# A change to a kernel

A Trainium2 kernel in Tile. Each change is traced through the code before it is run; then its result is given, and at the end why.

## The inputs

From the reference program:

~~~python
D_MODEL = 2048
BATCH = 1
SEQ = 256
DEPTH = 2
N_A_LAYERS = DEPTH // 2
N_B_LAYERS = DEPTH - N_A_LAYERS
MEM_LEN = 256
MEM_HEADS = 4
MEM_HEAD_DIM = 128
MEM_WIDTH = MEM_HEADS * MEM_HEAD_DIM
MIX_WIDTH = D_MODEL
POOL_WIDTH = MIX_WIDTH - MEM_WIDTH
POOL_WINDOWS = (2, 4, 8, 16)
N_POOL_GROUPS = len(POOL_WINDOWS)
POOL_GROUP = POOL_WIDTH // N_POOL_GROUPS
DIFF_HEAD_DIM = 64
DIFF_V_DIM = 2 * DIFF_HEAD_DIM
DIFF_HEADS = POOL_WIDTH // DIFF_V_DIM
DIFF_QK_WIDTH = DIFF_HEADS * DIFF_HEAD_DIM
DIFF_V_WIDTH = DIFF_HEADS * DIFF_V_DIM
KV_WIDTH = 2 * DIFF_QK_WIDTH + DIFF_V_WIDTH
ROPE_THETA = 500000.0
ROPE_DIM = DIFF_HEAD_DIM // 4
D_FF = 4 * D_MODEL
Q_BLOCK = 128
EPS = 1e-6
NEG_INF = -1e30
kernel_name = 'yoco_pool_diffattn_memory_hybrid'
_drawn_inputs = setup_inputs
def setup_inputs(seed: int = 0) -> dict:
    key = jax.random.key(seed)
    ks = jax.random.split(key, 20)
    f32 = jnp.float32
    def nrm(k, shape, scale):
        return jax.random.normal(k, shape, f32) * scale
    def gain(k, shape, noise=0.02):
        return 1.0 + noise * jax.random.normal(k, shape, f32)
    return {
        'x': nrm(ks[0], (BATCH, SEQ, D_MODEL), 1.0),
        'mem': nrm(ks[1], (BATCH, MEM_LEN, D_MODEL), 1.0),
        'mix_norm': gain(ks[2], (DEPTH, D_MODEL)),
        'w_in': nrm(ks[3], (DEPTH, D_MODEL, MIX_WIDTH), D_MODEL ** -0.5),
        'w_out': nrm(ks[4], (DEPTH, MIX_WIDTH, D_MODEL), 0.5 * MIX_WIDTH ** -0.5),
        'mem_norm': gain(ks[5], (DEPTH, D_MODEL)),
        'w_mem_kv': nrm(ks[6], (DEPTH, D_MODEL, 2 * MEM_WIDTH), D_MODEL ** -0.5),
        'mem_q_norm': gain(ks[7], (DEPTH, MEM_HEAD_DIM)),
        'mem_k_norm': gain(ks[8], (DEPTH, MEM_HEAD_DIM)),
        'ffn_norm': gain(ks[9], (DEPTH, D_MODEL)),
        'w_ff1': nrm(ks[10], (DEPTH, D_MODEL, D_FF), D_MODEL ** -0.5),
        'w_ff2': nrm(ks[11], (DEPTH, D_FF, D_MODEL), 0.5 * D_FF ** -0.5),
        'pool_w': nrm(ks[12], (N_A_LAYERS, N_POOL_GROUPS, POOL_GROUP, POOL_GROUP), POOL_GROUP ** -0.5),
        'pool_scale': gain(ks[13], (N_A_LAYERS, POOL_WIDTH), 0.1),
        'kv_norm': gain(ks[14], (D_MODEL,)),
        'w_kv': nrm(ks[15], (D_MODEL, KV_WIDTH), D_MODEL ** -0.5),
        'k_norm': gain(ks[16], (DIFF_HEAD_DIM,)),
        'q_norm': gain(ks[17], (N_B_LAYERS, DIFF_HEAD_DIM)),
        'diff_lambda': nrm(ks[18], (N_B_LAYERS, 4, DIFF_HEAD_DIM), 0.1),
        'subln_norm': gain(ks[19], (N_B_LAYERS, DIFF_V_DIM)),
    }
def setup_inputs(seed=0):
    import zlib
    import numpy as np
    out = dict(_drawn_inputs(seed))
    spreads = {}
    factors = {'mix_norm': 6.318,
     'mem_norm': 8.0,
     'mem_q_norm': 8.0,
     'mem_k_norm': 8.0,
     'ffn_norm': 3.539,
     'kv_norm': 8.0,
     'k_norm': 8.0,
     'q_norm': 8.0,
     'subln_norm': 8.0}
    for name, (base, spread) in spreads.items():
        noise = np.random.default_rng([zlib.crc32(name.encode()), seed]).standard_normal(out[name].shape)
        drawn = base * np.exp(spread * noise) if base else spread * noise
        out[name] = __import__('jax').numpy.asarray(drawn.astype(out[name].dtype))
    for name, factor in factors.items():
        out[name] = (out[name] * factor).astype(out[name].dtype)
    return out
~~~

## The kernel

This version passes the check below. Parts that the changes do not touch are left out, as marked.

~~~python
import math
from contextlib import ExitStack
import numpy as np
import concourse.bass as bass
import concourse.tile as tile
from concourse import mybir
from concourse._compat import with_exitstack
F32 = mybir.dt.float32
F32R = mybir.dt.float32r
BF16 = mybir.dt.bfloat16
AF = mybir.ActivationFunctionType
ALU = mybir.AluOpType
AX = mybir.AxisListType
PSUM = bass.MemoryType.PSUM
P = 128
T = 256
NK = 16
HEADS = 12
EPS = 1e-6
LAM_INIT = 0.8 - 0.6 * math.exp(-0.3)
NH = 725
# ... lines 22 to 28 stand in the diff
G_PS, G_MQ, G_MK, G_QN, G_KN, G_SUB = 112, 124, 126, 128, 129, 130
G_QR, G_KR = 131, 163
NPAR = 195
C_ID, C_MASK, C_COS, C_SIN, C_INV = 0, 128, 256, 288, 320
NCST = 336
NLAM = 256
WIN = (2, 4, 8, 16)
# ... lines 36 to 42 left out
class Plan:
    def __init__(self):
        self.entries = []
        self.npos = 0
        self.jobs = []
        self.slabs = []
        self.whole = set()
    def close(self):
        prep = []
        for job in self.jobs:
            if job[0] == "N" and job[1] // 2 in self.whole:
                if job[1] % 2:
                    continue
# ... lines 56 to 58 left out
            prep.append(job)
        self.prep = prep
        self.where = {job: i for i, job in enumerate(prep)}
        self.loads = []
        self.need = {}
        for p in prep:
            if p[0] == "K":
                self.loads += [("S", p[1], 0), ("S", p[1], 1)]
            elif p[0] == "N" and p[1] % 2 == 0:
                self.loads.append(("N", p[1] // 2))
            elif p[0] == "R":
                self.loads.append(("N", p[1]))
            self.need[p] = len(self.loads) - 1
        rows = sorted(self.loads, key=lambda r: r[0] == "N" and 8 * r[1] + 8 > self.npos)
        self.row = {r: h for h, r in enumerate(rows)}
        of = {}
        pos = 0
        for what in self.entries:
            of.setdefault(pos // 8, []).append(what)
            pos += what[4]
        self.order = []
        for r in rows:
            self.order += of[r[1]] if r[0] == "N" else self.slabs[r[1]][r[2]]
class Feed:
    def __init__(self, tc, wst, wpool, rows, plan, dry):
        self.tc, self.nc, self.wst, self.wpool, self.rows = tc, tc.nc, wst, wpool, rows
        self.plan, self.dry = plan, dry
# ... lines 86 to 88 left out
        self.raw = {}
# ... lines 90 to 92 left out
        if not dry:
            self.hi = wpool.tile([P, SLOTS * 512], F32R, name="hi_ring")
            self.lo = wpool.tile([P, SLOTS * 512], F32R, name="lo_ring")
            self.busy = [False] * (SLOTS + 2)
            self.at = 0
    def load(self, upto):
        while self.lp < min(upto, len(self.plan.loads)):
# ... lines 100 to 102 left out
            if r[0] == "N":
                n = min(1024, (self.plan.npos - 8 * r[1]) * P)
                t = self.wpool.tile([P, 1024], F32, tag="raw", bufs=RAWS, name=f"raw{h}")
            else:
                t = self.rows.tile([P, 1024], F32, tag="rows", bufs=3, name=f"slab{h}")
# ... lines 108 to 129 left out
        self.at = a + n
        return a
    def _split(self, job, src, n):
# ... lines 133 to 135 left out
        if a < SLOTS:
            hi, lo = self.hi[:, a * 512 : (a + n) * 512], self.lo[:, a * 512 : (a + n) * 512]
        else:
            c = (a - SLOTS) * 512
            hi, lo = (self.extra[:, b + c : b + c + n * 512] for b in (0, 1024))
# ... lines 141 to 146 left out
    def _prepare(self, p):
        sub, add = self.nc.vector.tensor_sub, self.nc.vector.tensor_add
# ... lines 149 to 169 left out
        if p[2] == 0:
            sub(t, t, ra[:, 512:1024])
        if p[2] == 2:
            two = rb.rearrange("p (a c) -> p a c", a=2)
            add(two, t.unsqueeze(1).to_broadcast([P, 2, 512]), two)
# ... lines 175 to 177 left out
    def fill(self, job):
        i = self.plan.where[job]
        while self.pp < min(i + 1 + AHEAD, len(self.plan.prep)):
            if not self._prepare(self.plan.prep[self.pp]):
                assert self.pp > i
                break
            self.pp += 1
    def free(self, job):
        for i in self.split.pop(job)[2]:
            self.busy[i] = False
    def skip(self, what):
        if self.dry:
            self.plan.entries.append(what)
        self.pos += what[4]
    def quad(self, what):
        job = ("N", self.pos // 4)
        if self.dry:
            self.plan.entries.append(what)
            if self.pos % 4 == 0:
                self.plan.jobs.append(job)
                if self.rows_whole:
                    self.plan.whole.add(self.pos // 8)
            return Nothing(), Nothing()
        if self.pos // 8 in self.plan.whole:
# ... lines 202 to 209 left out
    def block(self, what):
        hi, lo = self.quad(what)
        s = slice(self.pos % 4 * P, self.pos % 4 * P + P)
        return hi[:, s], lo[:, s]
    def used(self, n=1):
        self.pos += n
        if self.dry:
            self.plan.npos = self.pos
        elif (self.pos - 1) // 8 in self.plan.whole:
            if self.pos % 8 == 0:
                self.free(("R", self.pos // 8 - 1))
        elif self.pos % 4 == 0:
            self.free(("N", self.pos // 4 - 1))
    def slab(self, rows):
        if self.dry:
            self.plan.slabs.append(rows)
        self.slab_no += 1
        return self.slab_no - 1
    def job(self, n, j):
        job = ("S", n, j)
        if self.dry:
            self.plan.jobs.append(job)
            return Nothing(), Nothing()
        self.fill(job)
        return self.split[job][:2]
# ... lines 235 to 259 stand in the diff
    def __getitem__(self, key):
        p, k, *rest = key
        n = NK // 2
        if isinstance(k, slice):
            h = k.start // n
            k = slice(k.start - n * h, k.stop - n * h)
        else:
            h, k = divmod(k, n)
        return self.parts[h][(p, k, *rest)]
@with_exitstack
def trunk(ctx: ExitStack, tc: tile.TileContext, *args):
# ... lines 271 to 274 left out
    program(ctx, tc, plan, False, *args)
    return plan.order
def program(ctx, tc, plan, dry, xT, memT, par, lam, cst, wst, yT):
    nc = tc.nc
    cp = ctx.enter_context(tc.tile_pool(name="cp", bufs=1))
    sp = ctx.enter_context(tc.tile_pool(name="sp", bufs=1))
    wp = ctx.enter_context(tc.tile_pool(name="wp", bufs=1))
# ... lines 282 to 287 stand in the diff
    pend = {}
    now = [0]
    def at(d, fn, rank=0):
        pend.setdefault(now[0] + d, []).append((rank, fn))
    def tick():
        now[0] += 1
        for _, fn in sorted(pend.pop(now[0], []), key=lambda r: r[0]):
            fn()
    def flush():
        while pend:
# ... lines 298 to 300 left out
    def bk(tag, name, shape=(P, 512)):
        return pp.tile(list(shape), F32, tag=tag, bufs=1, name=name)
    turnm = [0]
    def mmt(name):
        turnm[0] += 1
        return bk(f"m{(turnm[0] - 1) % 3}", name)
    def stt(out, a, s, b, op0, op1, **kw):
        nc.vector.scalar_tensor_tensor(out=out, in0=a, scalar=s, in1=b, op0=op0, op1=op1, **kw)
    param = cp.tile([P, NPAR], F32, name="param")
    const = cp.tile([P, NCST - P], F32, name="const")
    def in_halves(name):
        return Halves(
            [sp.tile([P, NK // 2, 512], F32R, tag=f"S2{i}", name=f"{name}{i}") for i in "ab"]
        )
    memraw = sp.tile([P, NK, T], F32, tag="S1", name="memraw")
    resid = sp.tile([P, NK, T], F32, name="resid")
    gmem = cp.tile([P, NK], F32, name="gmem")
    nc.scalar.dma_start(gmem, par[:, G_MEM : G_MEM + NK])
    def load_mem(k, n):
        nc.sync.dma_start(memraw[:, k : k + n, :], memT[:, k : k + n, :])
    def load_x(k, n):
        nc.sync.dma_start(resid[:, k : k + n, :], xT[:, k : k + n, :])
    load_mem(0, 1)
    if not dry:
        feed.load(1)
    load_mem(1, 1)
    if not dry:
        feed.load(2)
    load_mem(2, 2)
    if not dry:
# ... lines 331 to 333 left out
    if not dry:
        feed.load(4)
    load_mem(5, 2)
    ident = const[:, C_ID : C_ID + P]
# ... lines 338 to 348 left out
    for _ in range(9):
# ... lines 350 to 352 left out
    def rsqrt(out, mean):
# ... lines 354 to 356 left out
        nc.scalar.activation(h, l, AF.Exp, bias=lnc, scale=-0.5)
# ... lines 358 to 360 left out
        stt(t2, mean, EPS, t, ALU.add, ALU.mult)
        stt(out, t2, 3.0 * CN * CN, h, ALU.subtract, ALU.mult, reverse0=True)
    def rough(lns, n):
        w = [cp.tile([P, 16], F32, tag="w8", bufs=8, name="rc")[:, :n] for _ in range(2)]
        for c, v, kw in lns:
            nc.scalar.activation(w[0][:, c], v, AF.Ln, **kw)
        nc.scalar.activation(w[1], w[0], AF.Exp, bias=lnc, scale=-0.5)
        return w[1]
    def rsqrt_cols(out, v, h=None):
        n = v.shape[-1]
        if h is None:
            h = rough([(slice(0, n), v, {})], n)
        w = [cp.tile([P, 16], F32, tag="w8", bufs=8, name="rc")[:, :n] for _ in range(2)]
# ... lines 374 to 378 left out
    def split_gain(dst, src, g):
        nc.scalar.activation(dst[:, 0:T], src, AF.Copy, scale=g)
        stt(dst[:, T : 2 * T], src, g, dst[:, 0:T].bitcast(F32), ALU.mult, ALU.subtract)
    def split_plain(dst, src):
        nc.scalar.copy(dst[:, 0:T], src)
        nc.vector.tensor_sub(dst[:, T : 2 * T], src, dst[:, 0:T].bitcast(F32))
    def a_part(ps, w, l, n, ks, xs, first=True, last=True):
        ks = list(ks)
        i = 0
        while i < len(ks):
            two = []
            for k in ks[i : i + (1 if feed.pos % 2 else 2)]:
                two.append((i, k, *feed.block((w, l, k, n, 1))))
                feed.used()
                i += 1
            for j, k, hi, lo in two:
                nc.tensor.matmul(ps, hi, xs[:, k, :], start=first and j == 0, stop=False)
# ... lines 396 to 402 left out
    def c_tile(ps, w, l, n, ks, xs):
        for i, k in enumerate(ks):
            hi, lo = feed.block((w, l, k, n, 1))
# ... lines 406 to 411 left out
    def wide_step(ps, what, xs, k, i=None, w_first=False):
        i = k if i is None else i
        hi, lo = feed.quad(what)
# ... lines 415 to 425 left out
    def b_tile(ps, w, l, c, xs):
        for k in range(NK - 2):
            wide_step(ps, (w, l, k, c, 4), xs, k)
        last = range(NK - 2, NK)
# ... lines 430 to 442 left out
    def rstd_from(name):
        st = stat("st_" + name)
        parts = tp.tile([P, 2, T], F32R, tag="rowsq", bufs=1, name="parts")
# ... lines 446 to 460 left out
        col = cp.tile([P, 2], F32, tag="c_" + name, name="c_" + name)
# ... lines 462 to 465 left out
    def key_rows(ps, cols, d):
        n = 512 // d
        raw = tp.tile([P, 2, 512], F32, tag="rows", bufs=3, name="krow")
# ... lines 469 to 471 left out
            sq = tp.tile([P, 512], F32, tag="rowsq", bufs=1, name="ksq")
# ... lines 473 to 480 left out
        for t in range(2):
            rows = raw[:, t, :].rearrange("p (h d) -> p h d", d=d)
# ... lines 483 to 486 left out
        raw = tp.tile([P, 2, 512], F32, tag="rows", bufs=3, name="qrow")
# ... lines 488 to 491 left out
            sq = tp.tile([P, 512], F32, tag="rowsq", bufs=1, name="qsq")
# ... lines 493 to 511 left out
    def rope(raw, tabs):
        rows = raw.rearrange("p t (h d) -> p t h d", d=64)
# ... lines 514 to 535 left out
    def turned(raw, i, tag):
        t4 = bk(tag, "tr", (P, 2, T))
# ... lines 538 to 543 left out
    def turn_rows(raw, i, dst, g, tag=None):
        nc.scalar.activation(dst, turned(raw, i, tag or ("o" if i else "t")), AF.Copy, scale=g)
    def turn_split(raw, i, dst, g, tag=None):
        t4 = turned(raw, i, tag or ("o" if i else "t"))
# ... lines 548 to 551 left out
    held = {}
    def mem_query(src, gq, cols):
# ... lines 554 to 568 left out
        def root(st):
# ... lines 570 to 572 left out
            def scale():
                rsqrt_cols(y, v2)
                nc.vector.tensor_mul(y, y, cols[0])
# ... lines 576 to 579 left out
    def mem_head(q, y, k, v, e, pT, out, lag, tag, o_tag):
        def scores():
# ... lines 582 to 592 left out
            for t in range(2):
                nc.scalar.activation(
                    e[:, t, :], s[:, t, :], AF.Exp, bias=m[:, t : t + 1], scale=y[:, t : t + 1],
                    accum_out=z[:, t : t + 1],
                )
            def norm():
                zr = cp.tile([P, 2], F32, tag="m2", bufs=12, name="mm_rec")
                nc.vector.reciprocal(zr, z)
                for t in range(2):
                    if o_tag == "o":
                        nc.scalar.activation(
                            e[:, t, :], e[:, t, :], AF.Copy, scale=zr[:, t : t + 1]
# ... lines 605 to 607 left out
            at(2, norm)
        def turn():
            t4 = bk("t", "mt", (P, 2, T))
            for mb in range(2):
                for t in range(2):
                    nc.tensor.transpose(
                        t4[:, mb, t * P : t * P + P], e[:, t, mb * P : mb * P + P], ident
                    )
            nc.scalar.copy(pT[:, 0], t4)
            nc.vector.tensor_sub(pT[:, 1], t4, pT[:, 0].bitcast(F32))
        def pv():
# ... lines 619 to 625 left out
            nc.scalar.copy(out[:, 0:T], o)
            nc.vector.tensor_sub(out[:, T : 2 * T], o, out[:, 0:T].bitcast(F32))
        at(lag, scores, 3)
        at(lag + 4, turn, 2)
        at(lag + 8, pv, 1)
# ... lines 631 to 645 left out
    def later_square(n):
        if n == 0:
            acc["x"] = vp.tile([P, T], F32, tag="acc", bufs=1, name="acc")
            nc.scalar.activation(acc["x"], resid[:, 0, :], AF.Square)
            return
        sq = vt("later")
        nc.scalar.activation(sq, resid[:, n, :], AF.Square)
        nc.vector.tensor_add(acc["x"], acc["x"], sq)
    def resid_add(ps, n):
        nc.vector.tensor_add(resid[:, n, :], resid[:, n, :], ps[:, 0:T])
        nc.vector.tensor_add(resid[:, n, :], resid[:, n, :], ps[:, T : 2 * T])
    def resid_done(n, splits, square=True):
        for dst, g in splits:
            split_gain(dst[:, n, :], resid[:, n, :], gcol(g + n))
# ... lines 660 to 666 stand in the diff
            za = sp.tile([P, NK, 512], F32R, tag="S1", name="za0")
        zb = sp.tile([P, NK, 512], F32R, tag=tag, name=f"zb{l}")
        room = sp.tile([P, 4096], F32, tag="big", name=f"room{l}")
        feed.extra = None if dry else sp.tile([P, 2048], F32R, tag="half", name=f"slot{l}")
        feed.rows_whole = True
        pairs = [room[:, 1024 * j : 1024 * j + 1024] for j in range(3)]
# ... lines 673 to 691 stand in the diff
            y = both(i)
            u, v = y[:, :, 0:T], y[:, :, T : 2 * T]
            part = pairs[i % 3].rearrange("p (a c) -> p a c", c=P)
            a11, a21, s3, s4, a12, a22, _, s2 = (part[:, c, :] for c in range(8))
            sums = pairs[i % 3].rearrange("p (a c) -> p a c", a=2)[:, :, T : 2 * T]
            def add():
                nc.vector.tensor_add(u, u, v)
            def relu():
                nc.scalar.activation(u, u, AF.Relu)
# ... lines 701 to 711 stand in the diff
                nc.vector.tensor_sub(
                    part[:, 6:8, :], a22.unsqueeze(1).to_broadcast([P, 2, P]), part[:, 1:3, :]
# ... lines 714 to 725 stand in the diff
        def narrow(ps, w, n, ks, src):
            for j in range(0, len(ks), 2):
                two = []
# ... lines 729 to 735 stand in the diff
                    nc.tensor.matmul(
                        ps[:, T : 2 * T], lo, src(k)[:, 0:T], start=False, stop=k == ks[-1]
                    )
                if j % 4 == 2:
                    tick()
        def up_tile(j, ps):
            narrow(ps, "w_ff1", j, list(range(NK)), lambda k: xs[:, k, :])
            if j == 1:
                r2c.append(columns("x")[1])
                r2.append(rstd_from("x"))
# ... lines 746 to 752 stand in the diff
            nc.vector.tensor_mul(d, d, r2[0])
            nc.vector.tensor_add(resid[:, n, :], resid[:, n, :], d)
        def down_tile(q, n, ps):
            ks = list(range(q * NK, q * NK + NK))
            if l == 1 and q == 3 and n == 7:
                narrow(ps, "w_ff2", n, ks[:12], z)
                end = mmt("end")
                nc.scalar.copy(douts[downs[0] % 2], ps)
                add_down(n, douts[downs[0] % 2])
                for k in ks[12:]:
                    hi, lo = feed.block(("w_ff2", l, k, n, 1))
                    zk = z(k)
                    nc.tensor.matmul(end[:, 0:T], hi, zk[:, 0:T], start=k == ks[12], stop=False)
                    nc.tensor.matmul(end[:, 0:T], hi, zk[:, T : 2 * T], start=False, stop=False)
# ... lines 767 to 778 stand in the diff
            def add():
                add_down(n, dout)
                if q == 3:
                    done(n)
# ... lines 783 to 794 stand in the diff
            sides = (
                ((0, lambda: plain(0, 0)), (1, lambda: summed(0))),
                ((2, lambda: summed(3)),),
                ((3, lambda: plain(1, 0)), (4, lambda: summed(1))),
# ... lines 799 to 841 stand in the diff
                    w = (2 * h + e) % 4 * P
# ... lines 843 to 889 stand in the diff
    sbs = [
        big[:, 1632 + i * 816 : 1632 + i * 816 + 816].rearrange("p (c t) -> p c t", c=3)
        for i in range(2)
    ]
    ebuf = big[:, 3264:3776].rearrange("p (a t) -> p a t", a=2)
    for u in ups:
        nc.vector.memset(u[:, :, 0:16], 0.0)
    mems = sp.tile([P, NK, 512], F32R, tag="S0", name="mems0")
# ... lines 898 to 900 left out
    def x_chunk(k):
        split_gain(xs[:, k, :], resid[:, k, :], gcol(G_MIX + k))
    def two_squares(key, src, k):
        two = src[:, k : k + 2, :].rearrange("p a t -> p (a t)")
        if k == 0:
            acc[key] = tp.tile([P, 2 * T], F32, tag="acc2", bufs=1, name="acc2")
            nc.scalar.activation(acc[key], two, AF.Square)
            return
        sq = tp.tile([P, 512], F32, tag="rowsq", bufs=1, name="sq2")
# ... lines 910 to 915 left out
    kps = [mmt("mk0") for _ in range(2)]
# ... lines 917 to 937 left out
    mem_c.extend(columns("mem"))
    pooled = sp.tile([P, NK, 512], F32R, tag="S1", name="pooled")
    mrow = key_rows(kps, mem_c, P)
    mk = half.rearrange("p (b h t) -> p b h t", b=2, h=4)
    mk = [mk[:, b] for b in range(2)]
    for i in range(2):
        at(8, lambda i=i: turn_split(mrow, 2 * i, [x[:, 2 * i : 2 * i + 2, :] for x in mk], gcol(G_MK)))
    mv = [tp.tile([P, 2, 512], F32R, tag="rows", bufs=3, name="mv0"), pooled[:, 12:14, :]]
    for t in range(2):
        g = mem_c[0][:, t : t + 1]
        nc.scalar.activation(mv[0][:, t, :], vps[t], AF.Copy, scale=g)
        stt(mv[1][:, t, :], vps[t], g, mv[0][:, t, :].bitcast(F32), ALU.mult, ALU.subtract)
    cat = sp.tile([P, NK, 512], F32R, tag="S0", name="cat0")
# ... lines 951 to 954 left out
    for i in range(2):
        lt = vt("lt")
        nc.vector.tensor_mul(lt[:, 0:64], lp[:, 2 * i, :], lp[:, 2 * i + 1, :])
        nc.vector.tensor_reduce(out=ld[:, i : i + 1], in_=lt[:, 0:64], axis=AX.X, op=ALU.add)
# ... lines 959 to 965 left out
    ps = [mmt("mq0"), bk("o", "mq0")]
# ... lines 967 to 977 left out
    mq0 = [
        tp.tile([P, 4, T], F32R, tag="rows", bufs=3, name="mq0"),
# ... lines 980 to 993 left out
    def group_u(g):
        up = ups[g % 2]
        for c in range(3):
            ps = mmt("u")
            a_part(ps, "w_in", 0, 3 * g + c, range(NK), xs)
            low = vt("u_c")
            nc.scalar.copy(low, ps[:, T : 2 * T])
            nc.vector.tensor_add(low, ps[:, 0:T], low)
            nc.vector.tensor_mul(up[:, c, 16:], low, x_r[0])
# ... lines 1003 to 1005 left out
        for i in range(g + 1):
            d = 1 << i
            lo = 2 * d - 1
            nxt = sbs[i % 2]
            steps.append((nxt[:, :, lo:], cur[:, :, lo:], cur[:, :, lo - d : 272 - d]))
            cur = nxt
        for i, (o, a, b) in enumerate(steps):
            at(i + 1, lambda o=o, a=a, b=b: nc.vector.tensor_add(o, a, b))
# ... lines 1014 to 1019 left out
        at(g + 2, mean)
        for c in range(3):
            at(g + 3 + c, lambda c=c: split_plain(pooled[:, 3 * g + c, :], res[:, c, :]))
    def group_w(g):
        for n in range(3):
            ps = bk(("n0", "n1", "o")[n], "pw")
            for i in range(3):
                hi, lo = feed.block(("pool_w", g, i, n, 1))
                x_i = pooled[:, 3 * g + i, :]
                nc.tensor.matmul(ps[:, 0:T], hi, x_i[:, 0:T], start=i == 0, stop=False)
                nc.tensor.matmul(ps[:, 0:T], hi, x_i[:, T : 2 * T], start=False, stop=False)
                nc.tensor.matmul(ps[:, 0:T], lo, x_i[:, 0:T], start=False, stop=i == 2)
# ... lines 1032 to 1035 left out
    def out_tiles(l, cat, lead, ks, fx, between):
        first = [mmt("wo") for _ in range(3)]
        for i, part in enumerate(lead):
            for n in range(3):
                a_part(first[n], "w_out", l, n, part, cat, first=i == 0, last=False)
        between()
        for n in range(NK):
            if n < 3:
                ps = first[n]
                a_part(ps, "w_out", l, n, ks, cat, first=False)
            else:
                ps = bk(f"n{n - 3}", "wo") if n < 5 else mmt("wo")
                a_part(ps, "w_out", l, n, sum(lead, []) + ks, cat)
            resid_add(ps, n)
            resid_done(n, [(fx, G_FFN + 16 * l)])
# ... lines 1051 to 1054 left out
    group_w(2)
    group_u(0)
    group_w(1)
    def last_group():
        group_w(0)
        flush()
    fx = in_halves("fx0")
# ... lines 1062 to 1068 stand in the diff
        nc.sync.dma_start(mraw[p], memT[:, 4 * p : 4 * p + 4, :])
    def mem_ring(k):
# ... lines 1071 to 1080 stand in the diff
        at(2 + n, lambda n=n: resid_done(n, [(x_kv, G_KV)], False))
        at(18 + n // 2, lambda n=n: later_square(n))
    x_mx = sp.tile([P, NK, 512], F32R, tag="S0", name="x_mx")
    for n in range(NK):
        at(30 + 2 * n, lambda n=n: split_gain(x_mx[:, n, :], resid[:, n, :], gcol(G_MIX + 16 + n)))
    c1 = []
    at(28, lambda: c1.extend(columns("x")))
    kv = sp.tile([P, 4096], F32, tag="big", name="big1")
# ... lines 1089 to 1091 left out
    kps = [mmt("mk1") for _ in range(2)]
    vps = [bk(f"n{i}", "mv1") for i in range(2)]
    for k in range(NK):
        if k + 3 < NK:
            mem_ring(k + 3)
        if k in (3, 7):
            mem_again(k // 4 + 2)
        for i, ps in enumerate((kps, vps)):
            wide_step(ps, ("w_mem_kv", 1, k, i, 4), mraw["ring"], k % 4, k)
    mrow1 = key_rows(kps, mem_c, P)
    for i in range(2):
        at(
# ... lines 1104 to 1106 left out
    mv1 = tp.tile([P, 2, 512], F32, tag="rows", bufs=3, name="mv1")
    for t in range(2):
        nc.scalar.activation(mv1[:, t, :], vps[t], AF.Copy, scale=mem_c[0][:, t : t + 1])
    cat1 = sp.tile([P, NK, 512], F32R, tag="S1", name="cat1")
    halves = (slice(0, 64), slice(64, 128))
    def turn_keys(rows, i, chunk):
        t4 = turned(rows, i, "o" if i else "t")
        m, h = chunk // 6, 2 * (chunk % 6)
        for g, r in enumerate(halves):
            high, low = (
                cat1[x, h + g : h + g + 3 : 2, m * T : m * T + T] for x in (r, halves[1 - g])
            )
            nc.scalar.activation(high, t4[r], AF.Copy, scale=gcol(G_KN)[r])
            stt(low, t4[r], gcol(G_KN)[r], high.bitcast(F32), ALU.mult, ALU.subtract)
# ... lines 1121 to 1124 left out
    def pair_of_banks(c, name):
        if c % 2:
            return [bk(f"n{i}", name) for i in range(2)]
        return [mmt(name) for _ in range(2)]
    for c in range(3):
        ps = pair_of_banks(c, "k1") if c else [mmt("k1"), bk("o", "k1")]
        b_tile(ps, "w_kv", 0, c, x_kv)
        rows = key_rows(ps, c1, 64)
        rope(rows, ktab)
        for i in range(2):
            at(
                10,
                lambda i=i, c=c, rows=rows: turn_keys(rows, 2 * i, 4 * c + 2 * i),
            )
    for c in range(3):
        ps = pair_of_banks(c + 1, "v1")
        b_tile(ps, "w_kv", 0, 3 + c, x_kv)
        for t in range(2):
            nc.scalar.activation(
                vv[:, t, 512 * c : 512 * c + 512], ps[t], AF.Copy, scale=c1[0][:, t : t + 1]
            )
    att = sp.tile([P, 4096], F32, tag="S2a", name="att")
# ... lines 1147 to 1150 left out
    e1b = [carve(512).rearrange("p (m t) -> p m t", m=2) for _ in range(2)]
    e0b = [carve(256).rearrange("p (m t) -> p m t", m=2) for _ in range(2)]
    ab = [carve(384) for _ in range(2)]
    aTb = [carve(384) for _ in range(2)]
    mkv = sp.tile([P, 2, 2, 1024], F32R, tag="S2b", name="mkv")
    pT1 = []
    def split_mem(i, src):
        for c in (0, 512):
            hi, lo = (mkv[:, i, b, c : c + 512] for b in range(2))
            nc.scalar.copy(hi, src[:, c : c + 512])
            nc.vector.tensor_sub(lo, src[:, c : c + 512], hi.bitcast(F32))
        if i:
            pT1.append(tp.tile([P, 2, 2, T], F32R, tag="rows", bufs=3, name="pT1"))
# ... lines 1164 to 1168 left out
    qodd = sp.tile([P, 4, 512], F32R, tag="half", name="qodd")
# ... lines 1170 to 1177 left out
    def turn_queries(rows, i, block, spot):
        t4 = bk(spot, "tq", (P, 2, T))
# ... lines 1180 to 1184 left out
        t4 = t4.rearrange("p m t -> p (m t)")
        if i == 0:
            for g, r in enumerate(halves):
                high, low, other = block[r, g, :], block[r, 2 + g, :], block[halves[1 - g], g, :]
# ... lines 1189 to 1195 left out
        both = wp.tile([P, 2, 512], F32R, tag="raw", bufs=RAWS, name="both")
# ... lines 1197 to 1211 left out
    def diff_head(h, q, y, lag):
# ... lines 1213 to 1216 left out
        def scores():
# ... lines 1218 to 1237 left out
            for t, s, e in ((1, s1, e1), (0, s0, e0)):
                for m in range(2):
                    c = 2 * t + m
                    nc.scalar.activation(
                        e[:, m, :], s[:, m, :], AF.Exp, bias=mx[:, c : c + 1],
                        scale=yh[:, t, m : m + 1], accum_out=z[:, c : c + 1],
# ... lines 1244 to 1254 left out
        def turn():
            dt = bk("t", "dt")
            sums = held.pop("sums", None)
            root = sums(dt[:, 384:388]) if sums else None
            for i in range(3):
                nc.tensor.transpose(dt[:, i * P : i * P + P], a[:, i * P : i * P + P], ident)
            nc.scalar.copy(aT, dt[:, 0:384])
            if root:
                root()
        osb = []
        def pv():
# ... lines 1266 to 1276 left out
            h2 = rough(
                [(slice(t, t + 1), ss[:, t : t + 1], dict(scale=1.0 / P, bias=ez[:, t : t + 1])) for t in range(2)],
                2,
            )
            def norm():
                v = cp.tile([P, 2], F32, tag="m2", bufs=12, name="o_v")
                stt(v, ss, 1.0 / P, ez, ALU.mult, ALU.add)
# ... lines 1284 to 1288 left out
                osb.append(x)
            at(1, norm)
        def back():
            f = bk("st", "o_t", (P, T))
            for t in range(2):
                nc.tensor.transpose(f[:, t * P : t * P + P], osb[0][:, t, :], ident)
            split_gain(cat1[:, h, :], f, gsub)
        at(lag, scores, 0)
        at(lag + 4, turn, -1)
        at(lag + 8, pv, -2)
        at(lag + 12, back, -1.5)
    for c in range(3):
        ps = pair_of_banks(0, "q1")
        b_tile(ps, "w_in_q", 1, c, x_mx)
        rows, v = query_rows(ps, c1, 64)
        rope(rows, qtab)
        y = query_scale(v, c1)
        for i in range(2):
# ... lines 1307 to 1309 left out
            at(
                4,
                lambda i=i, j=j, rows=rows, spot=spot: turn_queries(rows, 2 * i, qblocks[j % 2], spot),
# ... lines 1313 to 1318 left out
        ps = bk((ma, mb, mc, mb)[h], "mq1")
# ... lines 1320 to 1326 left out
    fx1 = sp.tile([P, NK, 512], F32R, tag="S0", name="fx1")
    spots = (mc, mb, "n0", "n1", ma)
    low = list(range(8))
    parts = [(0, low), (1, low), (0, [12, 8]), (1, [12, 8]), (2, low + [12, 8]), (3, low + [12, 8])]
    parts += [(n, [13, 9, 14]) for n in range(4)] + [(4, low + [12, 8, 13, 9, 14])]
    parts += [(n, [10, 15, 11]) for n in range(5)]
    opened = {}
    left = {n: NK for n in range(5)}
    for n, part in parts + [(n, range(NK)) for n in range(5, NK)]:
        first = n not in opened
        if first:
            opened[n] = bk(spots[n % 5], "wo")
        left[n] = left.get(n, NK) - len(part)
        a_part(opened[n], "w_out", 1, n, part, cat1, first=first, last=left[n] == 0)
        if left[n] == 0:
            resid_add(opened[n], n)
            if n < 5:
                at(2 + n, lambda n=n: resid_done(n, [(fx1, G_FFN + 16)]))
# ... lines 1345 to 1351 stand in the diff
def _constants():
    c = np.zeros((P, NCST), np.float32)
    c[:, C_ID : C_ID + P] = np.eye(P)
    c[:, C_MASK : C_MASK + P] = np.where(np.arange(P)[None, :] > np.arange(P)[:, None], -1e30, 0.0)
    pos = np.arange(T, dtype=np.float32)
    inv = np.float32(500000.0) ** (-(np.arange(8, dtype=np.float32) * np.float32(2.0)) / np.float32(16.0))
    ang = (pos[:, None] * inv[None, :].astype(np.float32)).astype(np.float32)
    cos, sin = np.cos(ang), np.sin(ang)
    for t in range(2):
        r = slice(t * P, t * P + P)
# ... lines 1362 to 1365 left out
def _params(a):
# ... lines 1367 to 1375 left out
    for c, rows, g in ((G_QN, G_QR, a["q_norm"][0]), (G_KN, G_KR, a["k_norm"])):
# ... lines 1377 to 1379 left out
        p[:, rows : rows + 32] = np.concatenate([g[0:16], g[8:16], g[0:8]])[None]
    p[:, G_SUB] = a["subln_norm"][0]
    return p
def kernel(**inputs):
    import concourse.bacc as _bacc
    from concourse.bass_utils import run_bass_kernel_spmd as _run
    a = {k: np.asarray(v) for k, v in inputs.items()}
# ... lines 1387 to 1396 left out
    args = [
        nc.dram_tensor(n, v.shape, mybir.dt.from_np(v.dtype), kind="ExternalInput").ap()
        for n, v in arrays.items()
    ]
    args.append(nc.dram_tensor("in_w", (NH, P, 1024), F32, kind="ExternalInput").ap())
    args.append(nc.dram_tensor("out_y", (P, NK, T), F32, kind="ExternalOutput").ap())
# ... lines 1403 to 1405 left out
    mats = {n: a[n] for n in ("w_in", "w_out", "w_mem_kv", "w_ff1", "w_ff2")}
# ... lines 1407 to 1421 left out
~~~

## The check

Each version is built for the chip and then run in the instruction-level simulator with its race detector on. The run must end, and the outputs must be finite and agree with the reference within bounds. A version can fail by a data race, a semaphore race, a deadlock, NaN or inf, wrong values, a read of memory that it has not written, or a refusal by the build. The simulator fills memory that was never written with NaN and refuses most reads of bytes that still belong to an earlier tile. Tile gives a tile its slot at its first write; tiles of one tag take their slots in the order in which the code first writes them, while other ready work may be reordered; a deadlock over slots is found when the kernel is built.

## Change 1, to the kernel above

~~~diff
--- before.py
+++ after.py
@@ -22,7 +22,6 @@
 NBLK = 5800
 SLOTS, AHEAD, LOADS, KOFF, RAWS = 6, 3, 3, 2, 4
 LAG = 4
-DOWN = 36
 CN = 0.5 ** (1.0 / 3.0)
 LNC = math.log(CN)
 G_MIX, G_MEM, G_FFN, G_KV = 0, 32, 64, 96
@@ -235,25 +234,37 @@
     def job_used(self, n, j):
         if not self.dry:
             self.free(("S", n, j))
-def slab_plan(tiles):
+STEPS = (1, 2, 3, 4, 6, 7, 8, 10)
+NB = 24
+PHASES = (("A", 0, 7), ("B", 0, 14), ("A", 7, 21), ("B", 14, 24), ("A", 21, 32))
+RATE = 3.9
+def ffn_plan(tiles):
     ready = {}
     for t, what in enumerate(tiles):
         if what[0] == "f" and what[1] % 2:
             ready[what[1] // 2] = t + LAG
-    gaps = {}
-    t = ready[0]
-    for i in range(32):
-        t = max(t, ready[i])
-        groups = ((0,), (1, 2), (3,))
-        late = i - sum(ready[k] <= t for k in ready)
-        if late < -2 or t > len(tiles) - 12:
-            groups = ((0, 1), (2, 3))
-        if tiles[t] == ("d", 3, 0):
-            groups = ((0, 1, 2, 3),)
-        for g in groups:
-            gaps[t] = [(i, j) for j in g]
-            t += 1
-    return gaps
+    jobs = [(p, i, j) for p, (_, a, b) in enumerate(PHASES) for i in range(a, b) for j in range(4)]
+    items = []
+    credit = 0.0
+    phase = hold = 0
+    for t, what in enumerate(tiles):
+        credit = min(credit + RATE, 8.0)
+        if what == ("d", 3, 0):
+            credit = max(credit, 4.0)
+        while t >= hold and jobs and credit >= 1 and ready[jobs[0][1]] <= t:
+            p, i, j = jobs[0]
+            if p != phase:
+                items.append(("end", phase))
+                phase = p
+                hold = t + (4 if PHASES[p - 1][2] == NB else 1)
+                break
+            items.append(("s", *jobs.pop(0)))
+            credit -= 1
+            if not jobs:
+                items.append(("end", phase))
+        items.append(what)
+    assert not jobs
+    return items
 class Halves:
     def __init__(self, parts):
         self.parts = parts
@@ -282,6 +293,7 @@
     tp = ctx.enter_context(tc.tile_pool(name="tp", bufs=1))
     vp = ctx.enter_context(tc.tile_pool(name="vp", bufs=1))
     pp = ctx.enter_context(tc.tile_pool(name="pp", bufs=1, space=PSUM))
+    dp = ctx.enter_context(tc.tile_pool(name="dp", bufs=1, space=bass.MemoryType.DRAM))
     nc.scalar.preload_act_table_set("natural_log_exp_and_others")
     feed = Feed(tc, wst, wp, tp, plan, dry)
     acc = {}
@@ -660,7 +672,6 @@
         if square:
             add_square("x", resid[:, n, :], n == 0)
     def ffn(l, xs, tag, done):
-        ZS, SS = 22, 5
         if l:
             za = in_halves("za1")
         else:
@@ -673,19 +684,32 @@
         douts = [room[:, 3072 + 512 * j : 3584 + 512 * j] for j in range(2)]
         r2, r2c = [], []
         banks = []
-        made = [-1]
-        whole = [0]
-        ran = [0]
         downs = [0]
-        def zs(j, n=1):
-            s = j % ZS
-            t, s = (za, s) if s < NK else (zb, s - NK)
-            return t[:, s : s + n, :]
+        spots = [x[:, 2 * j : 2 * j + 2, :] for x in (za, zb) for j in range(8)]
+        for c in (8, 12):
+            x = resid[:, c : c + 4, :].bitcast(F32R)
+            spots.append(x.rearrange("p (a b) t -> p a (b t)", a=2))
+        spare = list(range(len(spots)))
+        zat, sat, due = {}, {}, {}
+        kept = dp.tile([P, 2048], F32, name=f"kept{l}")
+        nc.sync.dma_start(kept, resid[:, 8:16, :].rearrange("p a t -> p (a t)"))
+        def take(late=False):
+            n = len(spots) - 2 if late else len(spots)
+            s = min(x for x in spare if x < n)
+            spare.remove(s)
+            return s
+        def left(i, what):
+            due[i].remove(what)
+            if what in "AB" and not {"A", "B"} & set(due[i]):
+                spare.append(sat.pop(i))
+            if not due[i]:
+                spare.append(zat.pop(i))
+        def zs(i):
+            return spots[zat[i]]
         def z(j):
-            return zs(j)[:, 0, :]
+            return zs(j // 2)[:, j % 2, :]
         def sit(i):
-            s = ZS - NK + 2 * (i % SS)
-            return zb[:, s : s + 2, :].rearrange("p a c -> p (a c)")
+            return spots[sat[i]].rearrange("p a c -> p (a c)")
         def both(i):
             return pairs[i % 3].rearrange("p (a c) -> p a c", a=2)
         def convert(i, late):
@@ -701,11 +725,11 @@
             def square():
                 nc.scalar.activation(u, u, AF.Square)
             def high():
-                assert dry or (2 * i < ZS or downs[0] >= 8 * ((2 * i + 1 - ZS) // NK + 1)), i
-                nc.scalar.copy(zs(2 * i, 2)[:, :, 0:T], u)
+                zat[i] = take(i >= 24)
+                due[i] = ["A"] + (["B"] if i < NB else ["N"] * 8)
+                nc.scalar.copy(zs(i)[:, :, 0:T], u)
             def low():
-                whole[0] = 2 * i + 2
-                zz = zs(2 * i, 2)
+                zz = zs(i)
                 nc.vector.tensor_sub(zz[:, :, T : 2 * T], u, zz[:, :, 0:T].bitcast(F32))
             def combine():
                 nc.vector.tensor_sub(s3, a21, a11)
@@ -714,12 +738,11 @@
                 )
                 nc.vector.tensor_sub(s4, a12, s2)
             def sums_high():
-                assert dry or ran[0] > i - SS, i
+                sat[i] = take(i > 28)
                 nc.scalar.copy(sit(i)[:, 0:512].rearrange("p (a c) -> p a c", a=2), sums)
             def sums_low():
                 h, l = (sit(i)[:, c : c + 512].rearrange("p (a c) -> p a c", a=2) for c in (0, 512))
                 nc.vector.tensor_sub(l, sums, h.bitcast(F32))
-                made[0] = i
             steps = (add, relu, square, high, low, combine, sums_high, sums_low)
             for d, fn in zip(late, steps):
                 at(d, fn)
@@ -729,7 +752,6 @@
                 for k in ks[j : j + 2]:
                     two.append((k, *feed.block((w, l, k, n, 1))))
                     feed.used()
-                assert dry or w == "w_ff1" or whole[0] > ks[j + 1]
                 for k, hi, lo in two:
                     nc.tensor.matmul(ps, hi, src(k), start=k == ks[0], stop=False)
                 for k, hi, lo in two:
@@ -746,7 +768,7 @@
                 nc.scalar.activation(r2[0], r2[0], AF.Square)
             nc.scalar.copy(pairs[j // 2 % 3][:, 512 * (j % 2) : 512 * (j % 2) + 512], ps)
             if j % 2:
-                convert(j // 2, (1, 1, 2, 2, 3, 4, 5, 6) if j == 63 else (1, 2, 3, 4, 6, 7, 8, 10))
+                convert(j // 2, (1, 1, 2, 2, 3, 4, 5, 6) if j == 63 else STEPS)
         def add_down(n, dout):
             d = dout[:, 0:T]
             nc.vector.tensor_add(d, d, dout[:, T : 2 * T])
@@ -767,12 +789,16 @@
                     nc.tensor.matmul(end[:, 0:T], lo, zk[:, 0:T], start=False, stop=k == ks[-1])
                     feed.used()
                 tick()
+                for i in range(24, 32):
+                    left(i, "N")
                 rest = douts[(downs[0] + 1) % 2][:, 0:T]
                 nc.vector.tensor_mul(rest, end[:, 0:T], r2[0])
                 nc.vector.tensor_add(resid[:, n, :], resid[:, n, :], rest)
                 done(n)
                 return
             narrow(ps, "w_ff2", n, ks, z)
+            for i in range(24, 32):
+                left(i, "N")
             dout = douts[downs[0] % 2]
             downs[0] += 1
             nc.scalar.copy(dout, ps)
@@ -783,12 +809,16 @@
             at(1, add)
         def bank():
             return pp.tile([P, 512], F32, tag="st", bufs=1, name="x_bank")
-        def slab_jobs(i):
+        def slab_jobs(p, i):
+            half, begin, end = PHASES[p]
             n = feed.slab(
-                [[("w_ff2", l, 2 * i + k, c, 4) for c in (2, 3)] for k in range(2)]
+                [
+                    [("w_ff2", l, 2 * i + k, c + 2 * (half == "A"), 4) for c in range(2)]
+                    for k in range(2)
+                ]
             )
             def plain(c, t):
-                zk = z(2 * i + c)
+                zk = zs(i)[:, c, :]
                 return zk[:, t * P : t * P + P], zk[:, T + t * P : T + t * P + P]
             def summed(c):
                 return sit(i)[:, c * P : c * P + P], sit(i)[:, 512 + c * P : 512 + c * P + P]
@@ -799,43 +829,65 @@
                 ((5, lambda: plain(1, 1)), (6, lambda: summed(2))),
             )
             def run(j):
-                assert dry or made[0] >= i, i
                 hi, lo = feed.job(n, j)
                 for c, (p, a) in enumerate(sides[j]):
                     s = slice(512 * c, 512 * c + 512)
                     (ah, al), ps = a(), banks[p]
-                    nc.tensor.matmul(ps, al, hi[:, s], start=i == 0, stop=False)
+                    nc.tensor.matmul(ps, al, hi[:, s], start=i == begin, stop=False)
                     nc.tensor.matmul(ps, ah, hi[:, s], start=False, stop=False)
-                    nc.tensor.matmul(ps, ah, lo[:, s], start=False, stop=i == 31)
+                    nc.tensor.matmul(ps, ah, lo[:, s], start=False, stop=i == end - 1)
                 feed.job_used(n, j)
                 if j == 3:
-                    ran[0] = i + 1
+                    left(i, half)
             return run
         def open_banks():
             ms = [f"m{(turnm[0] + i) % 3}" for i in range(3)]
             for p, tag in enumerate((*ms, "n0", "n1", "o", "t")):
                 banks.append(bk(tag, f"p{p}"))
-        def finish_banks():
+        part = {}
+        def finish_banks(p):
+            half, begin, end = PHASES[p]
             p1, p7, p6, p2, p3, p4, p5 = banks
-            low = tp.tile([P, 2, 512], F32, tag="rows", bufs=3, name="c_a")
-            upp = tp.tile([P, 2, 512], F32, tag="rows", bufs=3, name="c_b")
-            c11, c12 = upp[:, 0, :], upp[:, 1, :]
-            u, v = low[:, 0, :], low[:, 1, :]
+            banks.clear()
+            last = p == len(PHASES) - 1
+            mine = [take(p >= 3) for _ in range(1 + last)]
+            upp, low = (
+                *(spots[x].bitcast(F32) for x in mine),
+                room[:, 3072:4096].rearrange("p (a c) -> p a c", a=2),
+            )[:2]
+            x0, x2 = upp[:, 0, :], upp[:, 1, :]
+            x3, x1 = low[:, 0, :], low[:, 1, :]
             add, sub = nc.vector.tensor_add, nc.vector.tensor_sub
-            nc.scalar.copy(u, p1)
-            nc.scalar.copy(v, p5)
-            add(c11, u, p2)
-            sub(u, u, p6)
-            add(c12, v, u)
-            add(u, u, p7)
-            add(v, v, u)
-            add(u, u, p4)
-            add(c12, c12, p3)
-            for n in range(2):
-                for t, side in enumerate((upp, low)):
-                    nc.scalar.activation(side[:, n, :], side[:, n, :], AF.Copy, scale=r2c[0][:, t : t + 1])
+            nc.scalar.copy(x0, p1)
+            nc.scalar.copy(x1, p5)
+            sub(x2, x0, p6)
+            add(x3, x2, p7)
+            add(x0, x0, p2)
+            add(x2, x2, x1)
+            add(x2, x2, p3)
+            add(x1, x1, x3)
+            add(x3, x3, p4)
+            whole = end == (32 if half == "A" else NB)
+            if begin:
+                for side, old in zip((upp, low), part.pop(half)):
+                    nc.gpsimd.dma_start(side, old, accum_op=ALU.add)
+            if not whole:
+                part[half] = []
+                for c, side in enumerate((upp, low)):
+                    to = dp.tile([P, 2, 512], F32, tag=f"part{half}{begin}{c}", name=f"part{l}{p}{c}")
+                    nc.gpsimd.dma_start(to, side)
+                    part[half].append(to)
+            if not whole:
+                spare.extend(mine)
+                return
+            def scale():
+                for n in range(2):
+                    for t, side in enumerate((upp, low)):
+                        nc.scalar.activation(
+                            side[:, n, :], side[:, n, :], AF.Copy, scale=r2c[0][:, t : t + 1]
+                        )
             def turn(h):
-                c = 8 + 2 * h
+                c = 2 * h + 8 * (half == "A")
                 t4 = pp.tile([P, 2, T], F32, tag="t", bufs=1, name="ct")
                 for e in range(2):
                     n = (2 * h + e) // 4
@@ -843,47 +895,56 @@
                     for t, side in enumerate((upp, low)):
                         nc.tensor.transpose(t4[:, e, t * P : t * P + P], side[:, n, w : w + P], ident)
                 nc.vector.tensor_add(resid[:, c : c + 2, :], resid[:, c : c + 2, :], t4)
-                done(c)
-                done(c + 1)
+                if half == "A":
+                    done(c)
+                    done(c + 1)
+                if h == 3:
+                    spare.extend(mine)
+            at(8, scale)
             for h in range(4):
-                at(8 + h, lambda h=h: turn(h))
-        tiles = [("f", j) for j in range(NK)]
-        for q in range(3):
-            n = 0
-            for j in range(NK):
-                tiles.append(("f", NK * q + NK + j))
-                for _ in range((0, 2, 2, 1, 1, 1, 1)[j] if j < 7 else 0):
-                    tiles.append(("d", q, n))
-                    n += 1
-        ups = len(tiles)
-        tiles += [("d", 3, n) for n in range(8)]
-        gaps = slab_plan(tiles)
+                at(10 + h, lambda h=h: turn(h))
+        tiles = [("f", j) for j in range(4 * NK)] + [("d", 3, n) for n in range(8)]
+        items = ffn_plan(tiles)
+        ups = items.index(("d", 3, 0))
+        while items[ups - 1][0] != "f":
+            ups -= 1
         runs = {}
+        ends = [None]
         def go(part):
-            for t in part:
-                for i, j in gaps.get(t, ()):
+            for at_, what in part:
+                if what[0] == "s":
+                    p, i, j = what[1:]
                     if not banks:
                         open_banks()
-                    if i not in runs:
-                        runs[i] = slab_jobs(i)
-                    runs[i](j)
-                    if t == ups:
+                    if (p, i) not in runs:
+                        runs[p, i] = slab_jobs(p, i)
+                    runs[p, i](j)
+                    if at_ < first_down and at_ >= ups:
                         tick()
-                    if (i, j) == (31, 3):
-                        finish_banks()
-                        banks.append(None)
-                if t >= len(tiles) - 3:
+                    if (p, i, j) == (4, 29, 3):
+                        assert {16, 17} <= set(spare)
+                        back = resid[:, 8:16, :].rearrange("p a t -> p (a t)")
+                        nc.sync.dma_start(back, kept)
+                    continue
+                if what[0] == "end":
+                    finish_banks(what[1])
+                    ends[0] = True
+                    continue
+                if at_ == len(items) - 3:
                     feed.extra = None
-                ps = mmt("ff") if len(banks) != 7 else bank()
-                if tiles[t][0] == "f":
-                    up_tile(tiles[t][1], ps)
+                ps = bank() if banks or ends[0] else mmt("ff")
+                ends[0] = None
+                if what[0] == "f":
+                    up_tile(what[1], ps)
                 else:
-                    down_tile(*tiles[t][1:], ps)
-        go(range(ups))
+                    down_tile(*what[1:], ps)
+        first_down = items.index(("d", 3, 0))
+        items = list(enumerate(items))
+        go(items[:ups])
         def last():
-            go(range(ups, len(tiles)))
+            go(items[ups:])
             feed.rows_whole = False
-        return last
+        return last, first_down - ups + 4 * 8
     big = sp.tile([P, 4096], F32, tag="big", name="big0")
     half = sp.tile([P, 2048], F32R, tag="half", name="half0")
     ups = [big[:, i * 816 : i * 816 + 816].rearrange("p (c t) -> p c t", c=3) for i in range(2)]
@@ -1062,7 +1123,7 @@
     lead0 = [9, 10, 11, 6, 7, 8, 3, 4, 5, 12, 13, 14, 15]
     out_tiles(0, cat, [lead0], [0, 1, 2], fx, last_group)
     feed.skip(("w_ff1", 0, 0, 0, 4))
-    down = ffn(0, fx, "S0", lambda n: None)
+    down, ticks = ffn(0, fx, "S0", lambda n: None)
     mraw = {}
     def mem_again(p):
         mraw[p] = wp.tile([P, 4, T], F32, tag="raw", bufs=RAWS, name="memraw1")
@@ -1071,10 +1132,10 @@
         if k == 0:
             mraw["ring"] = sp.tile([P, 4, 512], F32R, tag="half", name="mring")
         split_gain(mraw["ring"][:, k % 4, :], mraw[k // 4][:, k % 4, :], gcol(G_MEM + 16 + k))
-    at(DOWN - 14, lambda: mem_again(0))
+    at(ticks - 14, lambda: mem_again(0))
     for k in range(3):
-        at(DOWN - 3 + k, lambda k=k: mem_ring(k))
-    at(DOWN - 2, lambda: mem_again(1))
+        at(ticks - 3 + k, lambda k=k: mem_ring(k))
+    at(ticks - 2, lambda: mem_again(1))
     down()
     x_kv = in_halves("x_kv")
     for n in range(NK):
@@ -1345,7 +1406,7 @@
             else:
                 resid_done(n, [(fx1, G_FFN + 16)])
     flush()
-    down = ffn(1, fx1, "S1", lambda n: nc.sync.dma_start(yT[:, n, :], resid[:, n, :]))
+    down, _ = ffn(1, fx1, "S1", lambda n: nc.sync.dma_start(yT[:, n, :], resid[:, n, :]))
     down()
     flush()
     assert feed.pos + 16 * feed.slab_no == NBLK, feed.pos
~~~

### Trace

1. Hunks in order.
   - `DOWN` goes.
   - `slab_plan` becomes `ffn_plan`: one list of tiles, slab jobs `("s",p,i,j)` and `("end",p)`.
   - A DRAM pool `dp` is added.
   - In `ffn`, the z ring becomes 18 `spots`: 16 in `za`/`zb`, and 2 laid over `resid[:, 8:16]`, which is saved to `kept`.
   - `convert` takes spots when it runs.
   - `down_tile` releases with `left(i,"N")`.
   - `slab_jobs` takes a phase; `finish_banks` runs five times, with DRAM partials and an accumulating DMA.
   - `go` walks the items; the test that clears `feed.extra` is rewritten.
   - Layer 0's caller uses `ticks`.

2. Weight count. Per layer there were 32 slabs and 4·8 down tiles: 512 + 512 blocks. Now there are 32 (A) + 24 (B) = 56 slabs, 896 blocks, and 8 down tiles, 128 blocks. Both give 1024, so `NBLK` and `NH` hold. A covers all i for columns 2,3. B covers i<24 for columns 0,1, and the down tiles cover k 48..63 for n 0..7. No term is missing or counted twice.

3. Recombination. Old: c11=p1+p2, c12=p5+p1-p6+p3, u=p1-p6+p7+p4, v=p5+p1-p6+p7. New: `x0` gets p1+p2. `x2`=p1-p6, then +p5+p3. `x3`=p1-p6+p7, read by `add(x1, x1, x3)` before `add(x3, x3, p4)`. The results agree, and each vector op has one PSUM input. The accumulating DMA is issued from gpsimd, which the Trainium skill's DMA page requires for accumulation.

4. Timetable of `ffn_plan`, credit by hand, ready[i]=2i+5.
   - Phase 0: i=k runs at t=5+2k, i=6 at t=17. `end 0` at t=17, credit 4.
   - Phase 1 (56 jobs): t=18 takes 7, leaving .9; job 52 (i=13) waits for t=31. `end 1` at t=31, credit 2.6.
   - Phase 2 (56): t=32 takes 6; 49 are done by t=43, three more at t=44 (i=20 is ready at 45), four at t=45. `end 2`, credit 1.2.
   - Phase 3 (40): t=46 takes 5, then 9, 12, 16, 20, 24, 28, 32, 36, and 40 at t=55 with credit .2. The credit test fails there, so `end 3` falls at t=56 and hold=60.
   - Phase 4 (44): credit is capped at 8 by t=57. t=60 takes 8, leaving 0. t=61: 3.9, takes 3. t=62..69 take 4 each, with remainders .8 down to .1. That is 8+3+32=43 after t=69. Job 44 runs at t=70, followed by `("end",4)`.
   Boundary sums near 4.0 at t=27, 37 and 47 can give 3 or 4, but the next tile makes up the difference, so later counts stand.

5. Are the spots enough, or does `min` meet an empty list? Before tile 17: z 0..7 and sums 0..6 make 15, plus one for `mine` 16. Before tile 31: z 7..14, sums 7..13, again 15+1. Before tile 45: z 14..21, sums 14..20, 15+1. Near t=58: 15 live, then z28, which is late and needs one of the 16 low spots; at most 15 can be taken, so one is free. `mine` of phase 3 returns 13 ticks after t=56, in tile 59, before sums28. The 18 spots suffice.

6. Does `assert {16, 17} <= set(spare)` hold? Job (4,29,3) is the 36th of phase 4, at t=68. Of z and sums, only z with i<24 and sums with i≤28 may sit there, and their A and B jobs precede it; `mine` of phases 0 to 2 is given back at once. `back` therefore refills `resid[:, 8:16]` from `kept`; the phase 4 turns that add to it are emitted later, and Tile orders overlapping accesses.

7. Does `turn` meet phase 4's bank of tag "t"? `end 3` is before tile 56 and turns fall at ticks 10..13. Tiles 56..59 give 16 ticks before `open_banks` at t=60, so they are emitted first. Does z31 exist when tile d0 reads it? The four slab jobs at t=64 tick, and `high`/`low` fall at 2 and 3. Yes.

8. The `feed.extra` test. Before: `if t >= len(tiles) - 3: feed.extra = None`, true for d5, d6 and d7. Now:
   `if what[0] == "end": ... continue`, and only after that
   `if at_ == len(items) - 3: feed.extra = None`.
   By step 4 the list ends `("d",3,5), ("s",4,31,3), ("end",4), ("d",3,6), ("d",3,7)`. With L items, d7 is L-1, d6 is L-2, and `("end",4)` is L-3. At L-3 the loop leaves by `continue`; at d6 and d7 equality is false. Does another shown line clear it? The next `feed.extra =` is `slot1` in layer 1's `ffn`. So after layer 0 it still names `slot0`.

9. Who else uses that slot? `slot0` has tag "half" in `sp`, bufs=1. `mem_ring(0)` makes `mring` with tag "half", first written at `ticks - 3` = 4+32-3 = 33, in the last down tile; later `qodd` takes the same tag. `_split` writes `self.extra[:, b + c : ...]` whenever the chosen `a` is `SLOTS` or more, and `busy` has `SLOTS + 2` places.
   The choice of `a` is in lines left out, but with `extra` still a tile nothing shown stops the two extra places from serving the blocks of layer 0's tail, the memory projection, `w_kv` and so on.

10. Consequence. `mring` needs `slot0` released, which requires all accessors of `slot0`, including those written after `mring`. In the memory loop `wide_step(ps, ..., mraw["ring"], ...)` multiplies `mring` by weight blocks, some split into `slot0`. Later splits reuse places freed only after those matmuls. So `mring` waits for the last use of `slot0`, and that use stands behind matmuls that read `mring`: a cycle over slots. With `slot0` in use past its successor's first write, the build finds a deadlock. A plain overwrite is less likely, since Tile orders accesses.

11. Remaining places. In layer 1 the same uncleared name does no harm: no later "half" tile follows. `ticks` is 36, the old `DOWN`. Phase 4's turns come 2..5 ticks after `down()` and precede `resid_done(8)` at 10.

12. Weighing. Arithmetic, spots and banks close. The open fault is step 8: the equality lands on the `end` item, so the extra weight slot is never given up while `mring` wants its memory. The forecast is a slot deadlock found at build; the unseen choice of ring place leaves some doubt.

Verdict before the run: it deadlocks (chance of passing: 14 in 100).

### Result

The version deadlocked.

~~~text
DeadlockException: Deadlock detected!
Tile mring_8139 (needed by I-8140, InstActivation from kernel.py::392) is waiting for a slot of tag 'half' of pool 'sp' (bufs=1); all of that tag's slots are held by slot0_2624.
Tile raw347_8243 (needed by I-8244, InstDMACopy from kernel.py::111) is waiting for a slot of tag 'raw' of pool 'wp' (bufs=4); all of that tag's slots are held by memraw1_7959, memraw1_8155, raw345_8157, raw346_8207.
If the tiles on a line above must be live at the same time, raise bufs= for their tag or give some of them another tag.
  line 1464, in kernel: with tile.TileContext(nc) as tc:
~~~

## Trying a fix

Steps 8 to 10 found it: `mring_8139` waits for tag 'half', held by `slot0_2624`, because the equality meets `("end",4)`. The `raw347_8243` line follows from it, as `memraw1_7959` awaits its ring splits. The repair must clear `feed.extra` before tile `("d", 3, 5)`, as before the change.

~~~diff
--- before.py
+++ after.py
@@ -931,5 +931,5 @@
                     ends[0] = True
                     continue
-                if at_ == len(items) - 3:
+                if what == ("d", 3, 5):
                     feed.extra = None
                 ps = bank() if banks or ends[0] else mmt("ff")
~~~

Naming the tile makes the test independent of slab and end items, in both layers. Jobs already split into `slot0` reach at most the first half of d6, so `mring` in d7 finds it released. Slab job (4,31,3) now runs with six ring places, likely enough for three jobs of two. Tick counts stay as they were. The deadlock may have hidden a fault in values or ordering of the accumulating DMA or the `kept` copy. Chance of passing: 77 in 100.

The patched version was refused by the build.

~~~text
DOES NOT COMPILE: [INTERNAL_ERROR] [NCC_INLA001] Unhandled exception with message: === BIR verification failed ===
Reason: Instruction output is consumed by FP32r matmult I-2898 but is not rounded to FP32r
Instruction: I-8070
Opcode: TensorCopy
Instruction Source: (TensorCopy: I-8070)Source Kernel "kernel:"File "kernel.py",line 861
Output index: 0
Argument AP:
Access Pattern: [[8192,128],[1,512]]
Offset: 2048
Memory Location: {za0_2621}@SB<0,22560>(128x32768)#Internal DebugInfo: <za0_2621||[128, 16, 512]>
[cut]
~~~

### A second try, on top of the first

The deadlock is gone and a refusal that it hid now shows. `I-8070` at line 861, `nc.scalar.copy(x0, p1)`, writes unrounded F32 into spot 2 of `za0_2621`, which the FP32r matmul `I-2898` reads. The message is cut afterwards. The change set this off with `spots[x].bitcast(F32)`; its two spots over F32 `resid` mix the types likewise. Rounding the sums would lose bits, so F32 storage must hold them. At ends 0 to 3 the next pair not yet begun is idle, and the dout quarter of `room` is free; at end 4 all three pairs are. Without `mine`, live z and sums peak at 16, after tiles 17, 31, 45 and 59, so `za` and `zb` suffice.

~~~diff
--- before.py
+++ after.py
@@ -687,14 +687,9 @@
         downs = [0]
         spots = [x[:, 2 * j : 2 * j + 2, :] for x in (za, zb) for j in range(8)]
-        for c in (8, 12):
-            x = resid[:, c : c + 4, :].bitcast(F32R)
-            spots.append(x.rearrange("p (a b) t -> p a (b t)", a=2))
+        filled = [0]
         spare = list(range(len(spots)))
         zat, sat, due = {}, {}, {}
-        kept = dp.tile([P, 2048], F32, name=f"kept{l}")
-        nc.sync.dma_start(kept, resid[:, 8:16, :].rearrange("p a t -> p (a t)"))
-        def take(late=False):
-            n = len(spots) - 2 if late else len(spots)
-            s = min(x for x in spare if x < n)
+        def take():
+            s = min(spare)
             spare.remove(s)
             return s
@@ -726,5 +721,5 @@
                 nc.scalar.activation(u, u, AF.Square)
             def high():
-                zat[i] = take(i >= 24)
+                zat[i] = take()
                 due[i] = ["A"] + (["B"] if i < NB else ["N"] * 8)
                 nc.scalar.copy(zs(i)[:, :, 0:T], u)
@@ -739,5 +734,5 @@
                 nc.vector.tensor_sub(s4, a12, s2)
             def sums_high():
-                sat[i] = take(i > 28)
+                sat[i] = take()
                 nc.scalar.copy(sit(i)[:, 0:512].rearrange("p (a c) -> p a c", a=2), sums)
             def sums_low():
@@ -768,4 +763,5 @@
                 nc.scalar.activation(r2[0], r2[0], AF.Square)
             nc.scalar.copy(pairs[j // 2 % 3][:, 512 * (j % 2) : 512 * (j % 2) + 512], ps)
+            filled[0] = j + 1
             if j % 2:
                 convert(j // 2, (1, 1, 2, 2, 3, 4, 5, 6) if j == 63 else STEPS)
@@ -851,9 +847,7 @@
             banks.clear()
             last = p == len(PHASES) - 1
-            mine = [take(p >= 3) for _ in range(1 + last)]
-            upp, low = (
-                *(spots[x].bitcast(F32) for x in mine),
-                room[:, 3072:4096].rearrange("p (a c) -> p a c", a=2),
-            )[:2]
+            idle = (filled[0] + 1) // 2
+            mine = (pairs[idle % 3], pairs[(idle + 1) % 3] if last else room[:, 3072:4096])
+            upp, low = [x.rearrange("p (a c) -> p a c", a=2) for x in mine]
             x0, x2 = upp[:, 0, :], upp[:, 1, :]
             x3, x1 = low[:, 0, :], low[:, 1, :]
@@ -879,5 +873,4 @@
                     part[half].append(to)
             if not whole:
-                spare.extend(mine)
                 return
             def scale():
@@ -899,9 +892,7 @@
                     done(c)
                     done(c + 1)
-                if h == 3:
-                    spare.extend(mine)
-            at(8, scale)
+            at(1, scale)
             for h in range(4):
-                at(10 + h, lambda h=h: turn(h))
+                at(2 + h, lambda h=h: turn(h))
         tiles = [("f", j) for j in range(4 * NK)] + [("d", 3, n) for n in range(8)]
         items = ffn_plan(tiles)
@@ -922,8 +913,4 @@
                     if at_ < first_down and at_ >= ups:
                         tick()
-                    if (p, i, j) == (4, 29, 3):
-                        assert {16, 17} <= set(spare)
-                        back = resid[:, 8:16, :].rearrange("p a t -> p (a t)")
-                        nc.sync.dma_start(back, kept)
                     continue
                 if what[0] == "end":
~~~

All writes to `za` and `zb` are now F32R, and `resid` feeds no such matmul. The tight place is end 3: the pair's first half is overwritten after tick 4 of tile 56, its second after tile 57, so scale moves to tick 1 and turns to ticks 2 to 5. Spots have no slack at sixteen; a miscount would raise in `min(spare)`. The accumulating DMA and the partials in DRAM have not yet been seen to run. Chance of passing: 76 in 100.

The patched version passed the check.

The run confirms both cures together: `slot0` is given up, and F32 sums no longer share tiles with F32R operands. It was not run on a chip. Given up are the spots over `resid` with `kept`, and ticks between the accumulating DMA and the turns. No run tested alone whether the `resid` spots would be refused. "must clear" before `("d", 3, 5)` is unproven: clearing at d6 was not tried. What the first try says of the jobs already split into `slot0` and of the six ring places rests on the left-out choice of `a`; the run bears out only that the version builds and passes.

## Why change 1 failed

A tag with one slot passes to its next tile only after the last access to the tile that holds it, so no access to `slot0` may depend on work that needs `mring`; clearing `feed.extra` in time stops such accesses. The code and the first message give that rule. Before the change, `t >= len(tiles) - 3` protected it: the test was true at three tiles and no `continue` stood in front of it. Likely a split that comes after the waiting load still wrote `slot0`; the message does not name it.

The second rule comes from the build's refusal: what a TensorCopy such as `I-8070` writes where an FP32r matmul reads has to be written rounded to FP32r. The refused copy is numbered after the matmul, so the verifier likely goes by location, not by order. Before the change the recombination had its own F32 tiles of tag "rows", and `za` and `zb` were written as F32R.

On a chip. The build stops while the instructions are being ordered, so no program exists and nothing reaches a chip.

The trace in hindsight. Step 8 decided the deadlock, on step 4's count, which holds. The result settles that `slot0` was still held when `mring` asked, as steps 9 and 10 expected.

Step 3 is false in "each vector op has one PSUM input": of the seven vector ops five have one, and `add(x2, x2, x1)` and `add(x1, x1, x3)` have none. That they are legal in this respect survives.

Steps 9 and 10 rested on the left-out choice of `a`. Step 10 closed the cycle through ring places and matmuls on `mring`; the message shows "raw" slots held by `memraw1` tiles, a link the trace did not name.

Step 12 found one open fault. The first try's run showed another: step 5 counted the spots that `mine` takes, but no step asked about their dtype, so step 12's "spots" close in number only. In the patched version `mine` takes none, so sixteen spots are enough.

To carry over. When a loop over tiles becomes a loop over mixed items, evaluate each position test at the final indices, especially an equality placed after a `continue`. If it releases a one-slot tag, find the next tile of that tag. When a tile is reused through `bitcast`, check the dtype of every writer against what its matmuls read.
